# A change to a kernel

A Trainium2 kernel in raw Bass. Each change is traced through the code before it is run; then its result is given, and at the end why.

## The inputs

From the reference program:

~~~python
D_MODEL = 1024
BATCH = 1
SEQ = 512
DEPTH = 2
DEC_BATCH = 1
DEC_SEQ = 32
PAST_LEN = 128
CHUNK = 64
N_EVEN = (DEPTH + 1) // 2
N_ODD = DEPTH // 2
EPS = 1e-6
NEG_INF = -1e30
A_WIDTH = D_MODEL // 2
A_CONV = 3
B_HEADS = 8
B_KV_HEADS = 2
B_HEAD_DIM = 64
IDX_HEADS = 8
IDX_DIM = 32
TOPK_MAX = 256
Q_BLOCK = 128
REL_BUCKETS = 32
REL_MAX_DIST = 128
RNN_WIDTH = D_MODEL
RNN_BLOCKS = 8
RNN_BLOCK = RNN_WIDTH // RNN_BLOCKS
C_CONV = 4
RG_C = 8.0
MEM_LEN = 256
X_HEADS = 4
X_HEAD_DIM = D_MODEL // X_HEADS
D_FF = 2816
F_CONV = 3
EVEN_SIZES = (A_WIDTH, A_WIDTH, A_WIDTH, B_HEADS * B_HEAD_DIM, B_KV_HEADS * B_HEAD_DIM,
              B_KV_HEADS * B_HEAD_DIM, IDX_HEADS * IDX_DIM, IDX_DIM, IDX_HEADS)
EVEN_IN = 3 * A_WIDTH + B_HEADS * B_HEAD_DIM + 2 * B_KV_HEADS * B_HEAD_DIM + IDX_HEADS * IDX_DIM + IDX_DIM + IDX_HEADS
EVEN_OUT = A_WIDTH + B_HEADS * B_HEAD_DIM
kernel_name = "hybrid_streaming_conv_dsa_rglru_step"
~~~

The reference program's inputs, by name, type and shape:

~~~text
x_prompt: float32 [1, 512, 1024]
x_sample: float32 [1, 32, 1024]
cache_b_k: float32 [1, 1, 128, 2, 64]
cache_b_v: float32 [1, 1, 128, 2, 64]
cache_b_kidx: float32 [1, 1, 128, 32]
state_a_conv: float32 [1, 1, 2, 512]
state_c_conv: float32 [1, 1, 3, 1024]
state_c_h: float32 [1, 1, 1024]
state_ffn_conv: float32 [2, 1, 2, 2816]
cache_mem_k: float32 [2, 1, 256, 4, 256]
cache_mem_v: float32 [2, 1, 256, 4, 256]
mem_prompt: float32 [1, 256, 1024]
rel_table: float32 [32, 8]
g_mix: float32 [2, 1024]
w_in_even: float32 [1, 1024, 2600]
a_conv_w: float32 [1, 3, 512]
b_q_norm: float32 [1, 64]
b_k_norm: float32 [1, 64]
w_out_even: float32 [1, 1024, 1024]
w_in_odd: float32 [1, 1024, 2048]
c_conv_w: float32 [1, 4, 1024]
c_conv_b: float32 [1, 1024]
c_w_a: float32 [1, 8, 128, 128]
c_b_a: float32 [1, 1024]
c_w_i: float32 [1, 8, 128, 128]
c_b_i: float32 [1, 1024]
c_lambda: float32 [1, 1024]
w_out_odd: float32 [1, 1024, 1024]
g_mem: float32 [2, 1024]
g_x: float32 [2, 1024]
w_xq: float32 [2, 1024, 1024]
w_xk: float32 [2, 1024, 1024]
w_xv: float32 [2, 1024, 1024]
x_q_norm: float32 [2, 256]
x_k_norm: float32 [2, 256]
w_xo: float32 [2, 1024, 1024]
g_ffn: float32 [2, 1024]
w_up: float32 [2, 1024, 5632]
f_conv_w: float32 [2, 3, 2816]
f_conv_b: float32 [2, 2816]
w_down: float32 [2, 2816, 1024]
~~~

## The kernel

This version passes the check below. Parts that the changes do not touch are left out, as marked.

~~~python
import math
from contextlib import ExitStack
import numpy as np
import concourse.bass as bass
from concourse import mybir
P = 128
PROMPT, GAP, SAMPLE = 512, 4, 32
SS = PROMPT + GAP
T = SS + SAMPLE
H = T // 2
D, KT = 1024, 8
PAST = 128
DEPTH = 2
HEADS, HD, IDX_HEADS, IDX_DIM = 8, 64, 8, 32
XHEADS, MEM = 4, 256
FF_T, HALF_T = 22, 11
KEYS = PROMPT + PAST + SAMPLE
EPS = 1e-6
NEG = -1e30
TAKEN = -3e38
CHUNK_MAX = HALF_T * P
F32 = mybir.dt.float32
F32R = mybir.dt.float32r
BF16 = mybir.dt.bfloat16
ALU = mybir.AluOpType
ACT = mybir.ActivationFunctionType
AXX = mybir.AxisListType.X
PAR_FIELDS = [("g_mix", 16), ("g_x", 16), ("g_ffn", 16), ("g_mem", 16), ("xq", 4), ("xk", 4), ("bq", 1),
              ("bk", 1), ("a_w", 12), ("c_w", 32), ("c_b", 8), ("ba", 8), ("bi", 8), ("lam", 8),
              ("f_w", 132), ("f_b", 44), ("a_hist", 16), ("c_hist", 32), ("f_hist", 176), ("h0", 8), ("eps", 1)]
PAR = {}
# ... lines 32 to 35 left out
PAR_COLS = _at
A_TILES = 4
EVEN_HEAD = 9
PHASES = [("in_even", EVEN_HEAD + 5 * A_TILES, 1024), ("mv0", 8, 1024), ("out_even", 8, 1024),
# ... lines 40 to 44 left out
C0, T0, COLS = {}, {}, []
_c = _t = 0
for _name, _n, _cols in PHASES:
    C0[_name], T0[_name] = _c, _t
# ... lines 49 to 51 left out
N_CHUNKS, N_EVICTS = _c, _t
MK_AT = [[("in_even", EVEN_HEAD + 5 * (_m // 2) + 1 + 2 * (_m % 2)) for _m in range(8)], [("gate", 2 * _m) for _m in range(8)]]
MKC = [[C0[_p] + _i for _p, _i in _row] for _row in MK_AT]
MKT = [[T0[_p] + _i for _p, _i in _row] for _row in MK_AT]
DVE_LO = range(C0["mv0"] + 2, C0["mv0"] + 8)
QTILES = [(128 * j, 128, 0, 128 * (j + 1), 0 if j == 0 else 16) for j in range(4)] + [(SS, SAMPLE, PROMPT, PAST + SAMPLE, 5)]
TOPK_TILES = [1, 2, 3, 4]
SC_OFF = {1: 0, 2: 256, 3: 640, 4: 1152}
MB_OFF = {0: 0, 1: 128, 2: 384, 3: 768, 4: 1280}
BIAS_OFF = {0: 384, 1: 256, 2: 128, 3: 0, 4: 256}
IDX_STEPS = [(j, h) for j in TOPK_TILES for h in range(IDX_HEADS)]
TOPK_ROUNDS = [(j, r) for j in TOPK_TILES for r in range(QTILES[j][4])]
UNITS = [(j, n, t) for j in range(5) for n in range(2) for t in range(4)]
STD_USES = [("n", 0), ("m", 0)] + [("h", u) for u in range(9)] + [("n", 1)] + [("h", u) for u in range(9, 13)] + [
    ("n", 2), ("n", 3)] + [("h", u) for u in range(13, 17)] + [("n", 4)] + [("h", u) for u in range(17, 21)] + [("n", 5)]
HN0 = {"in_even": 0, "mk0": 5, "xq0": 9, "mk1": 13, "xq1": 17}
READS = {"in_even": 0, "xq0": 1, "up0a": 2, "in_odd": 3, "xq1": 4, "up1a": 5}
FEEDS = {"out_even": 1, "xo0": 2, "down0b": 3, "out_odd": 4, "xo1": 5}
XUNITS = [0, 1, 2, 4, 3]
HN_BEFORE = [0, 9, 13, 13, 17, 21]
GAIN = [("g_mix", 0), ("g_x", 0), ("g_ffn", 0), ("g_mix", 8), ("g_x", 8), ("g_ffn", 8)]
class Steps:
    def __init__(self):
        self.base, self.local = 0, 0
    def next(self):
        self.local += 1
        return self.base + self.local
    def enter(self, i, per_turn):
        self.saved, self.per_turn = self.base + self.local, per_turn
        self.base, self.local = self.saved + i * per_turn, 0
    def leave(self, turns):
        assert self.local == self.per_turn, (self.local, self.per_turn)
        self.base, self.local = self.saved + turns * self.per_turn, 0
def build(nc, a, o, scratch, bands):
    ctx = ExitStack()
    with ctx:
        def at(name, shape, dt, offset):
            return nc.alloc_sbuf_tensor_at(name, shape, dt, offset=offset)
        def size(shape, dt):
            n = 2 if dt == BF16 else 4
            for s in shape[1:]:
                n *= s
            return -(-n // 32) * 32
        def pack(start, limit, items):
            out = []
            for name, shape, dt in items:
                out.append(at(name, shape, dt, start))
                start += size(shape, dt)
            assert start <= limit, (items[0][0], start, limit)
            return out
        tile_b = size([P, T], F32)
        X_AT = 16512
        XHL_AT = X_AT + KT * T * 4
        HHL_AT = XHL_AT + 2 * KT * T * 4
        HALF_B = size([P, HALF_T, T], F32)
        W_AT = HHL_AT + 2 * HALF_B
        C_AT = W_AT + 6 * CHUNK_MAX * 4
        END = 229344
        X = at("X", [P, KT, T], F32, X_AT)
        XH, XL = pack(XHL_AT, HHL_AT, [("XH", [P, KT, T], F32R), ("XL", [P, KT, T], F32R)])
        HH, HL = pack(HHL_AT, W_AT, [("HH", [P, HALF_T, T], F32R), ("HL", [P, HALF_T, T], F32R)])
        HTAIL, LTAIL = HHL_AT + KT * T * 4, HHL_AT + HALF_B + KT * T * 4
        WRAW = pack(W_AT, C_AT, [("WRAW0", [P, CHUNK_MAX], F32), ("WRAW1", [P, CHUNK_MAX], F32)])
        WHI = pack(W_AT + 2 * CHUNK_MAX * 4, C_AT, [("WHI0", [P, CHUNK_MAX], F32R), ("WHI1", [P, CHUNK_MAX], F32R)])
        WLO = pack(W_AT + 4 * CHUNK_MAX * 4, C_AT, [("WLO0", [P, CHUNK_MAX], F32R), ("WLO1", [P, CHUNK_MAX], F32R)])
        consts = [("RSTD", [P, T], F32), ("PR", [P, PAR_COLS], F32), ("CST", [P, 512], F32), ("CSTB", [P, 256], BF16),
                  ("RM", [P, MEM], F32), ("RMC", [P, 2], F32), ("SP", [P, 8], F32), ("NSP", [P, 2, 8], F32),
                  ("SPT", [P, 4, 8], F32), ("HB", [P, 16], F32), ("GQ", [P, 1], F32),
                  ("FST", [P, FF_T, 4], F32), ("AST", [P, 4, 4], F32), ("CSTATE", [P, 8, 6], F32),
                  ("HST", [P, 8, 2], F32), ("STAT", [P, 4, 40], F32)]
        M_AT = C_AT + sum(size(s, d) for _, s, d in consts)
        RSTD, PR, CST, CSTB, RM, RMC, SP, NSP, SPT, HB, GQ, FST, AST, CSTATE, HST, STAT = pack(C_AT, M_AT, consts)
        IDENT, ONES_D, ONES_X, ONES_B = (CST[:, 128 * i:128 * i + 128] for i in range(4))
        S_AT = M_AT + 4 * 8192
        MK, MV, CK, CV = pack(M_AT, S_AT, [("MK", [P, 8, MEM], F32), ("MV", [P, 2, D], F32), ("CK", [P, 8, MEM], F32),
                                           ("CV", [P, 2, D], F32)])
        MRAW = at("MRAW", [P, 8, MEM], F32, M_AT)
        SQ, SQA, STD = pack(S_AT, END, [("SQ", [P, 2, T], F32), ("SQA", [P, T], F32), ("STD", [P, T], F32)])
        S2 = S_AT + size([P, 2, T], F32) + 2 * tile_b
        IQ, KI, WQ = pack(M_AT + 8192, M_AT + 2 * 8192, [("IQ", [P, 2, T], F32), ("KI", [P, KEYS], F32), ("WQ", [P, 5, 8], F32)])
# ... lines 132 to 134 left out
        EB = at("EB", [P, 8, 512], F32, M_AT + 2 * 8192)
        BT, OH, RT, MSQ = pack(M_AT + 2 * 8192, S_AT, [("BT", [8, 640], F32), ("OH", [32, 640], F32),
                                                       ("RT", [32, 8], F32), ("MSQ", [P, 8, MEM], F32)])
        LG = at("LG", [P, 3, 512], F32, HTAIL)
        UB, CB = pack(HTAIL, HHL_AT + HALF_B, [("UB", [P, 552], F32), ("CB", [P, T], F32)])
        RL, YC = pack(LTAIL, W_AT, [("RL", [P, 2, 512], F32), ("YC", [P, T], F32)])
        KWB = at("KWB", [P, T], F32, HTAIL + 2208)
        PTS = at("PTS", [P, 2, 4, 4, P], F32, XHL_AT)
        MH = [at("MH0", [P, 8, MEM], F32R, HHL_AT + A_TILES * T * 4), at("MH1", [P, 8, MEM], F32R, M_AT + 2 * 8192)]
        ML = [at("ML0", [P, 8, MEM], F32R, HHL_AT + HALF_B + A_TILES * T * 4), at("ML1", [P, 8, MEM], F32R, M_AT + 3 * 8192)]
        QX = at("QX", [P, 8, T], F32, S2)
        PX0, PX1 = at("PX0", [P, 4, MEM], F32, HTAIL), at("PX1", [P, 4, MEM], F32, LTAIL)
        PTX = at("PTX", [P, 2, 2, 512], F32, XHL_AT)
        GB, YB, GE, H32 = pack(S2, END, [("GB", [P, 552], F32), ("YB", [P, T], F32), ("GE", [P, T], F32),
                                         ("H32", [P, T], F32)])
        RB, RA, RCV = pack(S2, END, [("RB", [P, 8, T], F32), ("RA", [P, 2, T], F32), ("RCV", [P, 552], F32)])
        RG = at("RG", [P, 8, T], F32, HHL_AT)
        RM2, RU = pack(HTAIL, HHL_AT + HALF_B, [("RM2", [P, 2, T], F32), ("RU", [P, T], F32)])
        RIG = at("RIG", [P, 2, T], F32, LTAIL)
        XHf, HHf, MHf = XH[:].bitcast(F32), HH[:].bitcast(F32), [m[:].bitcast(F32) for m in MH]
        WHIf = [w[:].bitcast(F32) for w in WHI]
        PS = nc.alloc_psum_tensor("PS", [P, 2, 2, 512], F32)
        AX = nc.alloc_psum_tensor("AX", [P, 4, 512], F32)
        PSB = PS[:].rearrange("p s h n -> p (s h) n")
        def score_bank(s, h):
            return PS[:, s % 2, h, :] if s else AX[:, 2 + h, :]
        def sem(name):
            return ctx.enter_context(nc.semaphore(name))
        raw_landed = [sem("raw_landed0"), sem("raw_landed1")]
        hi_done, lo_done, chunk_done, evicted = sem("hi_done"), sem("lo_done"), sem("chunk_done"), sem("evicted")
# ... lines 165 to 168 left out
        v_step, pool_init = sem("v_step"), sem("pool_init")
        xh_ready, xl_ready, sq_ready, sq_summed = sem("xh_ready"), sem("xl_ready"), sem("sq_ready"), sem("sq_summed")
        ssq_done, std_ready, std_read = sem("ssq_done"), sem("std_ready"), sem("std_read")
        hn_sq, hn_sum, hn_mm, hn_std, hn_out = sem("hn_sq"), sem("hn_sum"), sem("hn_mm"), sem("hn_std"), sem("hn_out")
# ... lines 173 to 176 left out
        mb_ready, yc_ready, yh_even, yl_even = sem("mb_ready"), sem("yc_ready"), sem("yh_even"), sem("yl_even")
        qk_done, lg_ready, exp_done, p_ready = sem("qk_done"), sem("lg_ready"), sem("exp_done"), sem("p_ready")
        pt_done, pt_read, pv_done = sem("pt_done"), sem("pt_read"), sem("pv_done")
        xs_done, xnm, xexp, xp, xt_done = sem("xs_done"), sem("xnm"), sem("xexp"), sem("xp"), sem("xt_done")
        xt_read, xpv_done, xyh, xyl = sem("xt_read"), sem("xpv_done"), sem("xyh"), sem("xyl")
        gb_ready, gconv0, gconv, gelu_done = sem("gb_ready"), sem("gconv0"), sem("gconv"), sem("gelu_done")
        hh_ready, hl_ready = sem("hh_ready"), sem("hl_ready")
# ... lines 184 to 187 left out
        def par(name, i=0, n=1):
            if isinstance(i, int):
                return PR[:, PAR[name][0] + i:PAR[name][0] + i + n]
            return PR[:, bass.ds(i + PAR[name][0], n)]
        def halves(ap):
            return ap.rearrange("p (h n) -> p h n", h=2)
        LEN = {p[0]: p[1] for p in PHASES}
        def key_mean(u):
            return AX[:, 0, :] if u < HN0["mk1"] else PS[:, MKT[1][0] % 2, 1, :]
        block = ctx.enter_context(nc.Block())
        @block.sync
        def _(sp):
            def load(c, src, cols, parity):
                if not isinstance(c, int) or c >= 2:
                    sp.wait_ge(lo_done, c - 1)
                sp.dma_start(WRAW[parity][:, 0:cols], src).then_inc(raw_landed[parity], 16)
            def stream(ph, first=0, last=None):
                c0 = C0[ph] + first
                with sp.Fori(0, ((LEN[ph] if last is None else last) - first) // 2) as i:
                    for k in range(2):
                        src = a["w_" + ph][i * 2 + (first + k)] if ph != "gate" else (a["w_gx"], a["w_gate"])[k][i]
                        load(i * 2 + (c0 + k), src, COLS[c0 + k], (c0 + k) % 2)
            def store(dst, src):
                sp.dma_start(dst, src).then_inc(out_stored, 16)
                return 1
# ... lines 213 to 280 left out
            def lo(c, cols, parity):
                pool.wait_ge(hi_done, c + 1)
                pool.tensor_tensor(WLO[parity][:, 0:cols], WRAW[parity][:, 0:cols], WHIf[parity][:, 0:cols],
                                   ALU.subtract).then_inc(lo_done, 1)
            def unused_columns(first, last):
                pool.memset(HHf[:, first:last, PROMPT:SS], 0.0).then_inc(pool_init, 1)
                pool.memset(HL[:].bitcast(F32)[:, first:last, PROMPT:SS], 0.0).then_inc(pool_init, 1)
# ... lines 288 to 309 left out
        def _(act):
            def hi(c, parity, cols, turn):
                act.wait_ge(raw_landed[parity], turn * 16 + 16)
                if not isinstance(c, int) or c >= 2:
                    act.wait_ge(chunk_done, c - 1)
                act.activation(WHI[parity][:, 0:cols], WRAW[parity][:, 0:cols], ACT.Copy).then_inc(hi_done, 1)
            def ahead(c):
                if c + 2 < N_CHUNKS:
                    hi(c + 2, c % 2, COLS[c + 2], (c + 2) // 2)
            def norm_tile(norm, m, k):
                g, g0 = GAIN[norm]
                if not isinstance(m, int) or 8 * norm + m >= 2:
                    act.wait_ge(sq_summed, m + (8 * norm - 1))
                act.activation(XH[:, m, :], X[:, m, :], ACT.Copy, scale=par(g, m + g0)).then_inc(xh_ready, 1)
                act.activation(SQ[:, k, :], X[:, m, :], ACT.Square).then_inc(sq_ready, 1)
            def std_free(use):
                at_ = STD_USES.index(use)
                if at_:
                    act.wait_ge(std_read, at_)
            def std(norm):
                act.wait_ge(ssq_done, norm + 1)
                std_free(("n", norm))
                act.activation(halves(STD[:]), AX[:, 0:2, 0:H], ACT.Sqrt, bias=par("eps")).then_inc(std_ready, 1)
            def head_square(u, src, ready):
                act.wait_ge(evicted, ready)
                if u:
                    act.wait_ge(hn_mm, u)
                dst = SQ[:, 0, :] if u < 5 else SQ[:, :, 0:MEM] if src.shape[-1] == MEM else SQ[:]
                act.activation(dst, src, ACT.Square).then_inc(hn_sq, 1)
            def head_std(u, memory):
                act.wait_ge(hn_mm, u + 1)
                std_free(("h", u))
                out, src = (STD[:, 0:MEM], key_mean(u)[:, 0:MEM]) if memory else (halves(STD[:]), AX[:, 0:2, 0:H])
                act.activation(out, src, ACT.Sqrt, bias=par("eps")).then_inc(hn_std, 1)
            def residual(ph):
                norm, c0, t0 = FEEDS.get(ph), C0[ph], T0[ph]
                def tile(m, k):
                    if norm is not None:
                        act.wait_ge(evicted, m + (t0 + 1))
                        norm_tile(norm, m, k)
                with act.Fori(0, LEN[ph] // 2 - 1) as i:
                    for k in range(2):
                        c = c0 + 2 + k
                        hi(i * 2 + c, c % 2, COLS[c], i + c // 2)
                        tile(i * 2 + k, k)
                for m in (LEN[ph] - 2, LEN[ph] - 1):
                    ahead(c0 + m)
                    tile(m, m % 2)
            def memory_high(l, m):
                if m == 0:
                    act.wait_ge(mem_landed, 16 * (l + 1))
                act.activation(MH[l][:, m, :], MRAW[:, m, :], ACT.Copy, scale=par("g_mem", 8 * l + m)).then_inc(mh_ready, 1)
            def key_square(l, hd):
                head_square(HN0[f"mk{l}"] + hd, MK[:, 2 * hd:2 * hd + 2, :], MKT[l][2 * hd + 1] + 1)
# ... lines 364 to 402 left out
            def conv_high(t):
                act.wait_ge(yc_ready, t + 1)
                act.activation(HH[:, t, :], YC[:], ACT.Copy).then_inc(yh_even, 1)
# ... lines 406 to 439 left out
            def evict_o(j):
                q0, nq = QTILES[j][0:2]
                act.wait_ge(pv_done, 2 * j + 2)
                src = AX[:, 2 + j % 2, 0:512].rearrange("p (t q) -> p t q", t=4)[:, :, 0:nq]
                act.activation(HH[:, 4:8, q0:q0 + nq], src, ACT.Copy).then_inc(yh_even, 1)
            for s in range(len(UNITS) + 5):
                if s < len(UNITS):
# ... lines 447 to 449 left out
                    act.activation(LG[0:nq, s % 3, 0:nk], LG[0:nq, s % 3, 0:nk], ACT.Exp, scale=-1.0,
                                   bias=STAT[0:nq, 0, s:s + 1], accum_out=STAT[0:nq, 1, s:s + 1]).then_inc(exp_done, 1)
                if 2 <= s < len(UNITS) + 2:
                    evict_pt(s - 2)
# ... lines 454 to 456 left out
            def cross(l):
                c0, u0, t0 = C0[f"xq{l}"], HN0[f"xq{l}"], T0[f"xq{l}"]
                ahead(c0)
                std(READS[f"xq{l}"])
                b = 5 * l
                def exponentials(s):
                    nq, px = (P if XUNITS[s] < 4 else SAMPLE), (PX0, PX1)[s % 2]
                    act.wait_ge(xnm, b + s + 1)
                    if s >= 2:
                        act.wait_ge(xt_done, b + s - 1)
                    for i in range(4):
                        act.activation(px[0:nq, i, :], score_bank(s, i // 2)[0:nq, 256 * (i % 2):256 * (i % 2) + 256],
                                       ACT.Exp, scale=1.0 / 16, bias=STAT[0:nq, 2, 4 * s + i:4 * s + i + 1],
                                       accum_out=STAT[0:nq, 3, 4 * s + i:4 * s + i + 1]).then_inc(xexp, 1)
                for hd in range(XHEADS):
                    ahead(c0 + 2 * hd + 1)
                    head_square(u0 + hd, QX[:, 2 * hd:2 * hd + 2, :], t0 + 2 * hd + 2)
                    if hd == 2:
                        exponentials(0)
                    if hd < XHEADS - 1:
                        ahead(c0 + 2 * hd + 2)
                        head_std(u0 + hd, False)
                for s in range(1, 7):
                    if s < 5:
                        exponentials(s)
                    if s < 6:
                        v = s - 1
                        act.wait_ge(xt_done, b + v + 1)
                        if v >= 2:
                            act.wait_ge(xpv_done, b + v - 1)
                        if XUNITS[v] < 4:
                            act.activation(PTX[:, v % 2, :, :], AX[:, 0:2, :], ACT.Copy).then_inc(xt_read, 1)
                        else:
                            act.activation(PTX[:, v % 2, 0, 0:256], AX[:, 0, 0:256], ACT.Copy).then_inc(xt_read, 1)
                    if s == 1:
                        head_std(u0 + XHEADS - 1, False)
                    if s >= 2:
                        v, u = s - 2, XUNITS[s - 2]
                        act.wait_ge(xpv_done, b + v + 1)
                        if u < 4:
                            act.activation(HH[:, 2 * u:2 * u + 2, 0:PROMPT], AX[:, 2:4, :], ACT.Copy).then_inc(xyh, 1)
                        else:
                            act.activation(HH[:, 0:8, SS:T], AX[:, 2, 0:256].rearrange("p (m q) -> p m q", q=SAMPLE),
                                           ACT.Copy).then_inc(xyh, 1)
            def ffn_up(l, half):
                ph = f"up{l}{half}"
                c0, t0, f0 = C0[ph], T0[ph], HALF_T * "ab".index(half)
                q0 = FF_T * l + f0
                def tile(f, between):
                    act.wait_ge(gb_ready, f + (q0 + 1))
                    act.activation(YB[:], GB[:, 4:552], ACT.Identity, scale=par("f_w", f * 3 + (3 * q0 + 2)),
                                   bias=par("f_b", f + q0)).then_inc(gconv0, 1)
                    act.wait_ge(gconv, f + (q0 + 1))
                    act.activation(GE[:], YB[:], ACT.Gelu_apprx_tanh).then_inc(gelu_done, 1)
                    between()
                    act.wait_ge(evicted, f * 2 + (t0 + 2))
                    act.activation(HH[:, f, :], H32[:], ACT.Copy).then_inc(hh_ready, 1)
                ahead(c0)
                if half == "a":
                    std(READS[ph])
                tile(0, lambda: ahead(c0 + 1))
                with act.Fori(0, HALF_T - 2) as i:
                    hi(i * 2 + (c0 + 4), c0 % 2, 1024, i + (c0 + 4) // 2)
                    tile(i + 1, lambda: hi(i * 2 + (c0 + 5), (c0 + 1) % 2, 1024, i + (c0 + 5) // 2))
                ahead(c0 + 20)
                tile(HALF_T - 1, lambda: ahead(c0 + 21))
            def softplus():
                act.activation(SP[:], par("lam", 0, 8), ACT.Abs).then_inc(lam_a, 1)
                act.wait_ge(lam_a, 1)
                act.activation(SP[:], SP[:], ACT.Exp, scale=-1.0).then_inc(lam_a, 1)
# ... lines 527 to 589 left out
        def _(pe):
            def product(out, wh, wl, xh, xl, start, stop):
                for w, xs, first, last in ((wh, xh, start, False), (wh, xl, False, False), (wl, xh, False, stop)):
                    for dst, x in zip(out, xs):
                        ins = pe.matmul(dst, w, x, start=first, stop=last)
                return ins
            def chunk(c, parity, t, slot, kt, rh, rl, ready=None, base=0, skip=0):
# ... lines 597 to 599 left out
                for k in range(kt):
# ... lines 601 to 604 left out
                    ins = product([PS[:, slot, i, 0:c_.stop - c_.start] for i, c_ in enumerate(cut)],
                                  WHI[parity][:, w], WLO[parity][:, w], [rh[:, k, c_] for c_ in cut],
                                  [rl[:, k, c_] for c_ in cut], k == 0, k == kt - 1)
                ins.then_inc(chunk_done, 1)
            def linear(ph, kt, rh, rl, ready, base, behind_first=None, first=0):
                c0, t0, n = C0[ph], T0[ph], LEN[ph]
                for m in (0, 1):
                    chunk(c0 + m, (c0 + m) % 2, t0 + m, (t0 + m) % 2, kt, rh, rl, ready if m == 0 else None, base)
                    if m == 0 and behind_first:
                        behind_first()
                with pe.Fori(1, n // 2) as i:
                    for k in range(2):
                        chunk(i * 2 + (c0 + k), (c0 + k) % 2, i * 2 + (t0 + k), (t0 + k) % 2, kt, rh, rl)
            def mean_square(norm):
                pe.wait_ge(sq_summed, 8 * norm + 8)
                if HN_BEFORE[norm]:
                    pe.wait_ge(hn_std, HN_BEFORE[norm])
                for i in range(2):
                    ins = pe.matmul(AX[:, i, 0:H], ONES_D, SQA[:, i * H:(i + 1) * H], start=True, stop=True)
                ins.then_inc(ssq_done, 1)
            def head_mean(u):
                if u < 5:
                    pe.wait_ge(hn_sq, u + 1)
                    cuts, src, ones = [(0, H), (H, T)], SQ[:, 0, :], ONES_B
                else:
                    pe.wait_ge(hn_sum, u - 4)
                    cuts = [(0, MEM)] if 5 <= u < 9 or 13 <= u < 17 else [(0, H), (H, T)]
                    src, ones = SQA[:], ONES_X
                if u:
                    pe.wait_ge(hn_std, u)
                for i, (lo_, hi_) in enumerate(cuts):
                    out = key_mean(u) if cuts[0][1] == MEM else AX[:, i, :]
                    ins = pe.matmul(out[:, 0:hi_ - lo_], ones, src[:, lo_:hi_], start=True, stop=True)
                ins.then_inc(hn_mm, 1)
            c0, t0 = C0["in_even"], T0["in_even"]
            def even_chunk(i):
                chunk(c0 + i, (c0 + i) % 2, t0 + i, (t0 + i) % 2, KT, XH, XL, xl_ready if i == 0 else None, 0)
# ... lines 642 to 680 left out
            def key_chunk(l, m):
                c, t = MKC[l][m], MKT[l][m]
                chunk(c, c % 2, t, t % 2, KT, MH[l], ML[l], ml_ready if m == 0 else None, 8 * l, COLS[c] - 1024)
# ... lines 684 to 756 left out
            def cross(l):
# ... lines 758 to 760 left out
                def scores(s):
                    u = XUNITS[s]
                    if s == 0 and l:
                        pe.wait_ge(xyl, b)
                    if s == 1:
                        pe.wait_ge(evicted, t0 + 8)
                    if s >= 3:
                        pe.wait_ge(xexp, 4 * (b + s) - 4)
                    pe.wait_ge(hn_out, u0 + min(u, 3) + 1)
                    if u == 4:
                        pe.wait_ge(cache_landed, 32 * (l + 1))
                    for i in range(4):
                        bank, cols = score_bank(s, i // 2), slice(256 * (i % 2), 256 * (i % 2) + 256)
                        for d in range(2):
                            if u < 4:
                                ins = pe.matmul(bank[:, cols], QX[:, 2 * u + d, P * i:P * i + P], MK[:, 2 * u + d, :],
                                                start=d == 0, stop=d == 1)
                            else:
                                ins = pe.matmul(bank[0:SAMPLE, cols], QX[:, 2 * i + d, SS:T], CK[:, 2 * i + d, :],
                                                start=d == 0, stop=d == 1)
                    ins.then_inc(xs_done, 1)
                def turn(s):
                    px = (PX0, PX1)[s % 2]
                    pe.wait_ge(xp, b + s + 1)
                    if s:
                        pe.wait_ge(xt_read, b + s)
                    if s < 2:
                        pe.wait_ge(hn_std, u0 + 3 + s)
                    for i in range(4):
                        for mb in range(2):
                            if XUNITS[s] < 4:
                                ins = pe.transpose(AX[:, mb, P * i:P * i + P], px[:, i, P * mb:P * mb + P], IDENT)
                            else:
                                at_ = 32 * (2 * i + mb)
                                ins = pe.transpose(AX[:, 0, at_:at_ + 32], px[0:32, i, P * mb:P * mb + P], IDENT[0:32, 0:32])
                    ins.then_inc(xt_done, 1)
                def values(s):
                    u = XUNITS[s]
                    pe.wait_ge(xt_read, b + s + 1)
                    if s or l:
                        pe.wait_ge(xyl, b + s)
                    if u < 4:
                        for d in range(2):
                            for mb in range(2):
                                ins = pe.matmul(AX[:, 2 + d, :], MV[:, mb, P * (2 * u + d):P * (2 * u + d) + P],
                                                PTX[:, s % 2, mb, :], start=mb == 0, stop=mb == 1)
                    else:
                        for m in range(8):
                            for mb in range(2):
                                at_ = 32 * (2 * (m // 2) + mb)
                                ins = pe.matmul(AX[:, 2, 32 * m:32 * m + 32], CV[:, mb, P * m:P * m + P],
                                                PTX[:, s % 2, 0, at_:at_ + 32], start=mb == 0, stop=mb == 1)
                    ins.then_inc(xpv_done, 1)
                for m in range(8):
                    chunk(c0 + m, (c0 + m) % 2, t0 + m, (t0 + m) % 2, KT, XH, XL, xl_ready if m == 0 else None, 8 * norm)
                    if m == 0:
                        mean_square(norm)
                    if m in (2, 4, 6):
                        head_mean(u0 + m // 2 - 1)
                    if m == 5:
                        scores(0)
                scores(1)
                turn(0)
                scores(2)
                pe.wait_ge(xt_read, b + 1)
                head_mean(u0 + 3)
                values(0)
                turn(1)
                for s in range(3, 5):
# ... lines 830 to 868 left out
        def _(dve):
            steps = Steps()
            def link(ins):
                ins.then_inc(v_step, 1)
                dve.wait_ge(v_step, steps.next())
            def norm_tile(norm, m, k):
                g, g0 = GAIN[norm]
                dve.wait_ge(xh_ready, m + (8 * norm + 1))
                dve.scalar_tensor_tensor(XL[:, m, :], X[:, m, :], par(g, m + g0), XHf[:, m, :], ALU.mult,
                                         ALU.subtract).then_inc(xl_ready, 1)
                dve.wait_ge(sq_ready, m + (8 * norm + 1))
                if not isinstance(m, int) or 8 * norm + m:
                    dve.wait_ge(sq_summed, m + 8 * norm)
                dve.tensor_tensor(SQA[:], SQA[:], SQ[:, k, :], ALU.add).then_inc(sq_summed, 1)
            def zero_sum(norm):
                if norm:
                    dve.wait_ge(ssq_done, norm)
                    dve.wait_ge(hn_out, HN_BEFORE[norm])
                link(dve.memset(SQA[:], 0.0))
            def rstd(norm):
                dve.wait_ge(std_ready, norm + 1)
                dve.reciprocal(RSTD[:], STD[:]).then_inc(std_read, 1)
                dve.wait_ge(std_read, STD_USES.index(("n", norm)) + 1)
            def evict(c, t, slot, dst, wait=True):
                dve.wait_ge(chunk_done, c + 1)
                dve.tensor_tensor(halves(dst), PS[:, slot, :, 0:H], halves(RSTD[:]), ALU.mult).then_inc(evicted, 1)
            def head_sum(u, cols):
                dve.wait_ge(hn_sq, u + 1)
                dve.wait_ge(hn_out, u)
                dve.tensor_tensor(SQA[:, 0:cols], SQ[:, 0, 0:cols], SQ[:, 1, 0:cols], ALU.add).then_inc(hn_sum, 1)
            def head_rstd(u, cols):
                dve.wait_ge(hn_std, u + 1)
                if 0 < u < 5:
                    dve.wait_ge(hn_out, u)
                dve.reciprocal(SQA[:, 0:cols], STD[:, 0:cols]).then_inc(std_read, 1)
                dve.wait_ge(std_read, STD_USES.index(("h", u)) + 1)
            def memory_low(l, m):
                dve.wait_ge(mh_ready, 8 * l + m + 1)
                dve.scalar_tensor_tensor(ML[l][:, m, :], MRAW[:, m, :], par("g_mem", 8 * l + m), MHf[l][:, m, :], ALU.mult,
                                         ALU.subtract).then_inc(ml_ready, 1)
# ... lines 909 to 922 left out
            def even(i, dst):
                evict(c0 + i, t0 + i, (t0 + i) % 2, dst)
# ... lines 925 to 971 left out
            def topk(n):
                for _ in range(min(n, len(rounds))):
                    j, r = rounds.pop(0)
                    nq, nk, turns = QTILES[j][1], QTILES[j][3], QTILES[j][4]
                    sc = SC[0:nq, SC_OFF[j]:SC_OFF[j] + nk]
                    link(dve.max(M8[0:nq, :], sc))
                    link(dve.match_replace(sc, M8[0:nq, :], sc, TAKEN))
                    if r == turns - 1:
                        dve.tensor_scalar(MB[0:nq, MB_OFF[j]:MB_OFF[j] + nk], sc, TAKEN * 0.5, NEG, ALU.is_gt,
                                          ALU.mult).then_inc(mb_ready, 1)
            def key_tile(l, m):
                dve.wait_ge(chunk_done, MKC[l][m] + 1)
                dve.tensor_tensor(MK[:, m, :], PS[:, MKT[l][m] % 2, 0, 0:MEM], RM[:], ALU.mult).then_inc(evicted, 1)
            def key_head(l, hd):
                head_rstd(HN0[f"mk{l}"] + hd, MEM)
                for d in range(2):
                    ins = dve.scalar_tensor_tensor(MK[:, 2 * hd + d, :], MK[:, 2 * hd + d, :], par("xk", 2 * l + d),
                                                   SQA[:, 0:MEM], ALU.mult, ALU.mult)
                ins.then_inc(hn_out, 1)
            def memory_values(l, ch):
                dve.wait_ge(chunk_done, C0[f"mv{l}"] + 4 * ch + 4)
                for mb in range(2):
                    ins = dve.tensor_scalar(MV[:, mb, 512 * ch:512 * ch + 512], PS[:, (T0[f"mv{l}"] + ch) % 2, mb, :],
                                            RMC[:, mb:mb + 1], None, ALU.mult)
                ins.then_inc(evicted, 1)
            def conv_low(t):
                dve.wait_ge(yh_even, t + 1)
                dve.tensor_tensor(HL[:, t, :], YC[:], HHf[:, t, :], ALU.subtract).then_inc(yl_even, 1)
                dve.wait_ge(yl_even, t + 1)
# ... lines 1001 to 1044 left out
            for s in range(len(UNITS) + 5):
# ... lines 1046 to 1063 left out
                if s >= 12 and (s - 12) % 8 == 0:
# ... lines 1065 to 1067 left out
                    src = AX[:, 2 + j % 2, 0:512].rearrange("p (t q) -> p t q", t=4)[:, :, 0:nq]
                    dve.tensor_tensor(HL[:, 4:8, q0:q0 + nq], src, HHf[:, 4:8, q0:q0 + nq], ALU.subtract).then_inc(yl_even, 1)
            def residual(ph):
                c0, t0, norm = C0[ph], T0[ph], FEEDS.get(ph)
                if norm is not None:
                    zero_sum(norm)
                with dve.Fori(0, LEN[ph] // 2) as i:
                    for k in range(2):
                        m = i * 2 + k
                        dve.wait_ge(chunk_done, m + (c0 + 1))
                        dve.tensor_tensor(halves(X[:, m, :]), PS[:, (t0 + k) % 2, :, 0:H], halves(X[:, m, :]), ALU.add).then_inc(evicted, 1)
                        if norm is not None:
                            dve.wait_ge(evicted, m + (t0 + 1))
                            norm_tile(norm, m, k)
            residual("out_even")
            def cross(l):
                c0, t0, u0 = C0[f"xq{l}"], T0[f"xq{l}"], HN0[f"xq{l}"]
                rstd(READS[f"xq{l}"])
                def query_head(hd):
                    head_rstd(u0 + hd, T)
                    for d in range(2):
                        ins = dve.scalar_tensor_tensor(QX[:, 2 * hd + d, :], QX[:, 2 * hd + d, :], par("xq", 2 * l + d),
                                                       SQA[:], ALU.mult, ALU.mult)
                    ins.then_inc(hn_out, 1)
                b = 5 * l
                def normalise(s):
                    nq, px = (P if XUNITS[s] < 4 else SAMPLE), (PX0, PX1)[s % 2]
                    dve.wait_ge(xexp, 4 * (b + s) + 4)
                    rs = STAT[0:nq, 3, 4 * s:4 * s + 4]
                    link(dve.reciprocal(rs, rs))
                    dve.tensor_tensor(px[0:nq, :, :], px[0:nq, :, :], rs.unsqueeze(2).to_broadcast([nq, 4, MEM]),
                                      ALU.mult).then_inc(xp, 1)
                def maximum(s):
                    nq = P if XUNITS[s] < 4 else SAMPLE
                    dve.wait_ge(xs_done, b + s + 1)
                    src = (PS[0:nq, s % 2, :, :] if s else AX[0:nq, 2:4, :]).rearrange("p h (i n) -> p (h i) n", i=2)
                    nm = STAT[0:nq, 2, 4 * s:4 * s + 4]
                    link(dve.tensor_reduce(nm, src, AXX, ALU.max, negate=True))
                    dve.tensor_scalar(nm, nm, 1.0 / 16, None, ALU.mult).then_inc(xnm, 1)
                def low_part(s):
                    u = XUNITS[s]
                    dve.wait_ge(xyh, b + s + 1)
                    if u < 4:
                        dve.tensor_tensor(HL[:, 2 * u:2 * u + 2, 0:PROMPT], AX[:, 2:4, :], HHf[:, 2 * u:2 * u + 2, 0:PROMPT],
                                          ALU.subtract).then_inc(xyl, 1)
                    else:
                        dve.tensor_tensor(HL[:, 0:8, SS:T], AX[:, 2, 0:256].rearrange("p (m q) -> p m q", q=SAMPLE),
                                          HHf[:, 0:8, SS:T], ALU.subtract).then_inc(xyl, 1)
                for hd in range(XHEADS):
                    evict(c0 + 2 * hd, t0 + 2 * hd, (t0 + 2 * hd) % 2, QX[:, 2 * hd, :])
                    if hd == 3:
                        normalise(0)
                    elif hd:
                        query_head(hd - 1)
                    evict(c0 + 2 * hd + 1, t0 + 2 * hd + 1, (t0 + 1) % 2, QX[:, 2 * hd + 1, :])
                    if hd == 3:
                        query_head(2)
                    head_sum(u0 + hd, T)
                    if hd == 2:
                        maximum(0)
                maximum(1)
                for s in range(2, 8):
                    if s < 6:
                        normalise(s - 1)
                    if s >= 3:
                        low_part(s - 3)
                    if s < 5:
                        maximum(s)
                    if s == 2:
                        query_head(XHEADS - 1)
            def ffn_up(l, half):
                ph = f"up{l}{half}"
                c0, t0, f0 = C0[ph], T0[ph], HALF_T * "ab".index(half)
                q0 = FF_T * l + f0
                if half == "a":
                    link(dve.memset(GB[:, 0:4], 0.0))
                    rstd(READS[ph])
                with dve.Fori(0, HALF_T) as f:
                    steps.enter(f, 2)
                    dve.wait_ge(chunk_done, f * 2 + (c0 + 1))
                    dve.tensor_tensor(halves(GB[:, 4:552]), PS[:, t0 % 2, :, 0:H], halves(RSTD[:]), ALU.mult).then_inc(evicted, 1)
                    dve.wait_ge(evicted, f * 2 + (t0 + 1))
                    dve.tensor_copy(FST[:, f + f0, 0:2], GB[:, 2 + PROMPT:4 + PROMPT])
                    dve.tensor_copy(FST[:, f + f0, 2:4], GB[:, 550:552])
                    dve.tensor_copy(GB[:, SS + 2:SS + 4], par("f_hist", f * 4 + 4 * q0, 2)).then_inc(gb_ready, 1)
                    dve.wait_ge(gconv0, f + (q0 + 1))
                    link(dve.scalar_tensor_tensor(YB[:], GB[:, 3:551], par("f_w", f * 3 + (3 * q0 + 1)), YB[:], ALU.mult, ALU.add))
                    dve.scalar_tensor_tensor(YB[:], GB[:, 2:550], par("f_w", f * 3 + 3 * q0), YB[:], ALU.mult,
                                             ALU.add).then_inc(gconv, 1)
                    dve.wait_ge(gelu_done, f + (q0 + 1))
                    link(dve.tensor_tensor(GE[:], GE[:], RSTD[:], ALU.mult))
                    dve.wait_ge(chunk_done, f * 2 + (c0 + 2))
                    dve.tensor_tensor(halves(H32[:]), PS[:, (t0 + 1) % 2, :, 0:H], halves(GE[:]), ALU.mult).then_inc(evicted, 1)
                    dve.wait_ge(hh_ready, f + (q0 + 1))
                    dve.tensor_tensor(HL[:, f, :], H32[:], HHf[:, f, :], ALU.subtract).then_inc(hl_ready, 1)
                steps.leave(HALF_T)
# ... lines 1164 to 1250 left out
def _feature_major(x, np_):
    return np_.ascontiguousarray(x.T.reshape(-1, P, x.shape[0]).transpose(1, 0, 2))
def _tokens_up(y, cols):
    return y[:, :, cols].transpose(2, 1, 0).reshape(-1, y.shape[0] * y.shape[1])
def _chunks(w, kt):
    k, m = w.shape
    return w.reshape(kt, P, m // P, P).transpose(2, 1, 0, 3).reshape(m // P, P, kt * P)
# ... lines 1258 to 1271 left out
def kernel(**inputs):
# ... lines 1273 to 1279 left out
    def tokens(prompt, sample):
        gap = zeros((GAP, prompt.shape[1]), np.float32)
        return _feature_major(cat([prompt, gap, sample], 0), np)
# ... lines 1283 to 1288 left out
    def cols(v):
        return v.reshape(-1, P).T
    def taps(w):
        return w.reshape(w.shape[0], -1, P).transpose(2, 1, 0).reshape(P, -1)
    def hist(s):
        s = cat([s, zeros((4 - s.shape[0], s.shape[1]), np.float32)], 0)
        return taps(s)
# ... lines 1296 to 1339 left out
    ins = {k: nc.dram_tensor(f"in_{k}", v.shape, mybir.dt.from_np(v.dtype), kind="ExternalInput").ap()
# ... lines 1341 to 1344 left out
    outs = {k: nc.dram_tensor(f"out_{k}", s, F32, kind="ExternalOutput").ap() for k, s in shapes.items()}
    scratch = nc.dram_tensor("bias_vectors", (8, 640), F32, kind="Internal").ap()
    bands = nc.dram_tensor("bias_bands", (HEADS, P, 512), F32, kind="Internal").ap()
# ... lines 1348 to 1350 left out
    def state(s, first, n):
        return s[:, :, first:first + n].transpose(2, 1, 0).reshape(1, 1, n, -1)
# ... lines 1353 to 1365 left out
~~~

## The check

Each version is built for the chip and then run in the instruction-level simulator with its race detector on. The run must end, and the outputs must be finite and agree with the reference within bounds. A version can fail by a data race, a semaphore race, a deadlock, NaN or inf, wrong values, a read of memory that it has not written, or a refusal by the build. The simulator fills memory that was never written with NaN and refuses most reads of bytes that still belong to an earlier tile. The race detector takes semaphore waits and drains, with what follows from them, as order. Queue order serves between TensorE's matmuls and transposes, except in the row-tile case below; on another engine it does not order a compute instruction's write after an earlier compute instruction's read, whatever the distance. It also counts as data races, when nothing orders them, two engines on one PSUM bank and 32-partition quadrant, reads included; two matmuls from different row tiles of one tiling mode into one bank and quadrant; and two Pool instructions in which different Q7 cores both read or both write the same 16 partitions, the cores being counted from each operand's start partition. A wait on an engine's compute instruction covers its earlier compute instructions. Most reads of SBUF or PSUM bytes last written under another tensor's name are refused, padding included.

## Change 1, to the kernel above

~~~diff
--- before.py
+++ after.py
@@ -22,6 +22,7 @@
 F32 = mybir.dt.float32
 F32R = mybir.dt.float32r
 BF16 = mybir.dt.bfloat16
+I32 = mybir.dt.int32
 ALU = mybir.AluOpType
 ACT = mybir.ActivationFunctionType
 AXX = mybir.AxisListType.X
@@ -62,8 +63,11 @@
 IDX_STEPS = [(j, h) for j in TOPK_TILES for h in range(IDX_HEADS)]
 TOPK_ROUNDS = [(j, r) for j in TOPK_TILES for r in range(QTILES[j][4])]
 UNITS = [(j, n, t) for j in range(5) for n in range(2) for t in range(4)]
-STD_USES = [("n", 0), ("m", 0)] + [("h", u) for u in range(9)] + [("n", 1)] + [("h", u) for u in range(9, 13)] + [
-    ("n", 2), ("n", 3)] + [("h", u) for u in range(13, 17)] + [("n", 4)] + [("h", u) for u in range(17, 21)] + [("n", 5)]
+STD_USES = [("n", 0), ("m", 0)] + [("h", u) for u in range(9)] + [("n", 2), ("n", 3)] + [
+    ("h", u) for u in range(13, 17)] + [("n", 5)]
+STD_NORMS = [0, 2, 3, 5]
+XNORMS = [1, 4]
+XCOL = 400
 HN0 = {"in_even": 0, "mk0": 5, "xq0": 9, "mk1": 13, "xq1": 17}
 READS = {"in_even": 0, "xq0": 1, "up0a": 2, "in_odd": 3, "xq1": 4, "up1a": 5}
 FEEDS = {"out_even": 1, "xo0": 2, "down0b": 3, "out_odd": 4, "xo1": 5}
@@ -118,9 +122,10 @@
                   ("RM", [P, MEM], F32), ("RMC", [P, 2], F32), ("SP", [P, 8], F32), ("NSP", [P, 2, 8], F32),
                   ("SPT", [P, 4, 8], F32), ("HB", [P, 16], F32), ("GQ", [P, 1], F32),
                   ("FST", [P, FF_T, 4], F32), ("AST", [P, 4, 4], F32), ("CSTATE", [P, 8, 6], F32),
-                  ("HST", [P, 8, 2], F32), ("STAT", [P, 4, 40], F32)]
+                  ("HST", [P, 8, 2], F32), ("STAT", [P, 4, 40], F32),
+                  ("XE", [P, 5], F32), ("RS", [P, XHEADS, 5], F32), ("RT5", [P, 2, 5], F32)]
         M_AT = C_AT + sum(size(s, d) for _, s, d in consts)
-        RSTD, PR, CST, CSTB, RM, RMC, SP, NSP, SPT, HB, GQ, FST, AST, CSTATE, HST, STAT = pack(C_AT, M_AT, consts)
+        RSTD, PR, CST, CSTB, RM, RMC, SP, NSP, SPT, HB, GQ, FST, AST, CSTATE, HST, STAT, XE, RS, RT5 = pack(C_AT, M_AT, consts)
         IDENT, ONES_D, ONES_X, ONES_B = (CST[:, 128 * i:128 * i + 128] for i in range(4))
         S_AT = M_AT + 4 * 8192
         MK, MV, CK, CV = pack(M_AT, S_AT, [("MK", [P, 8, MEM], F32), ("MV", [P, 2, D], F32), ("CK", [P, 8, MEM], F32),
@@ -177,6 +182,7 @@
         mb_ready, yc_ready, yh_even, yl_even = sem("mb_ready"), sem("yc_ready"), sem("yh_even"), sem("yl_even")
         qk_done, lg_ready, exp_done, p_ready = sem("qk_done"), sem("lg_ready"), sem("exp_done"), sem("p_ready")
         pt_done, pt_read, pv_done = sem("pt_done"), sem("pt_read"), sem("pv_done")
+        xe_ready = sem("xe_ready")
         xs_done, xnm, xexp, xp, xt_done = sem("xs_done"), sem("xnm"), sem("xexp"), sem("xp"), sem("xt_done")
         xt_read, xpv_done, xyh, xyl = sem("xt_read"), sem("xpv_done"), sem("xyh"), sem("xyl")
         gb_ready, gconv0, gconv, gelu_done = sem("gb_ready"), sem("gconv0"), sem("gconv"), sem("gelu_done")
@@ -189,6 +195,9 @@
             if isinstance(i, int):
                 return PR[:, PAR[name][0] + i:PAR[name][0] + i + n]
             return PR[:, bass.ds(i + PAR[name][0], n)]
+        def query_scale(s):
+            u = XUNITS[s]
+            return RS[:, u, 0:4] if u < 4 else RS[:, :, 4]
         def halves(ap):
             return ap.rearrange("p (h n) -> p h n", h=2)
         LEN = {p[0]: p[1] for p in PHASES}
@@ -330,6 +339,14 @@
                 act.wait_ge(ssq_done, norm + 1)
                 std_free(("n", norm))
                 act.activation(halves(STD[:]), AX[:, 0:2, 0:H], ACT.Sqrt, bias=par("eps")).then_inc(std_ready, 1)
+            def query_tile(l, hd, d):
+                m = 2 * hd + d
+                src = PS[:, (T0[f"xq{l}"] + m) % 2, :, 0:H]
+                act.wait_ge(chunk_done, C0[f"xq{l}"] + m + 1)
+                act.activation(halves(QX[:, m, :]), src, ACT.Copy, scale=par("xq", 2 * l + d))
+                if d == 0:
+                    act.wait_ge(*((hn_sum, HN0[f"xq{l}"] + hd - 5) if hd else (sq_summed, 8 * READS[f"xq{l}"] + 8)))
+                act.activation(halves(SQ[:, d, :]), src, ACT.Square).then_inc(evicted, 1)
             def head_square(u, src, ready):
                 act.wait_ge(evicted, ready)
                 if u:
@@ -457,7 +474,6 @@
             def cross(l):
                 c0, u0, t0 = C0[f"xq{l}"], HN0[f"xq{l}"], T0[f"xq{l}"]
                 ahead(c0)
-                std(READS[f"xq{l}"])
                 b = 5 * l
                 def exponentials(s):
                     nq, px = (P if XUNITS[s] < 4 else SAMPLE), (PX0, PX1)[s % 2]
@@ -466,16 +482,16 @@
                         act.wait_ge(xt_done, b + s - 1)
                     for i in range(4):
                         act.activation(px[0:nq, i, :], score_bank(s, i // 2)[0:nq, 256 * (i % 2):256 * (i % 2) + 256],
-                                       ACT.Exp, scale=1.0 / 16, bias=STAT[0:nq, 2, 4 * s + i:4 * s + i + 1],
+                                       ACT.Exp, scale=query_scale(s)[0:nq, i:i + 1], bias=STAT[0:nq, 2, 4 * s + i:4 * s + i + 1],
                                        accum_out=STAT[0:nq, 3, 4 * s + i:4 * s + i + 1]).then_inc(xexp, 1)
                 for hd in range(XHEADS):
+                    query_tile(l, hd, 0)
                     ahead(c0 + 2 * hd + 1)
-                    head_square(u0 + hd, QX[:, 2 * hd:2 * hd + 2, :], t0 + 2 * hd + 2)
+                    query_tile(l, hd, 1)
+                    if hd < XHEADS - 1:
+                        ahead(c0 + 2 * hd + 2)
                     if hd == 2:
                         exponentials(0)
-                    if hd < XHEADS - 1:
-                        ahead(c0 + 2 * hd + 2)
-                        head_std(u0 + hd, False)
                 for s in range(1, 7):
                     if s < 5:
                         exponentials(s)
@@ -488,8 +504,6 @@
                             act.activation(PTX[:, v % 2, :, :], AX[:, 0:2, :], ACT.Copy).then_inc(xt_read, 1)
                         else:
                             act.activation(PTX[:, v % 2, 0, 0:256], AX[:, 0, 0:256], ACT.Copy).then_inc(xt_read, 1)
-                    if s == 1:
-                        head_std(u0 + XHEADS - 1, False)
                     if s >= 2:
                         v, u = s - 2, XUNITS[s - 2]
                         act.wait_ge(xpv_done, b + v + 1)
@@ -619,9 +633,22 @@
                 pe.wait_ge(sq_summed, 8 * norm + 8)
                 if HN_BEFORE[norm]:
                     pe.wait_ge(hn_std, HN_BEFORE[norm])
+                if norm in XNORMS:
+                    token_means(XCOL, ONES_D).then_inc(ssq_done, 1)
+                    return
                 for i in range(2):
                     ins = pe.matmul(AX[:, i, 0:H], ONES_D, SQA[:, i * H:(i + 1) * H], start=True, stop=True)
                 ins.then_inc(ssq_done, 1)
+            def token_means(col, ones):
+                for i, (q0, nq) in enumerate([(0, P), (P, P), (2 * P, P), (3 * P, P), (SS, SAMPLE)]):
+                    ins = pe.matmul(AX[0:nq, 0, col + i:col + i + 1], SQA[:, q0:q0 + nq], ones[:, 0:1], start=True, stop=True)
+                return ins
+            def query_mean(u, l, hd):
+                if hd == 0:
+                    pe.wait_ge(xe_ready, l + 1)
+                pe.wait_ge(hn_sum, u - 4)
+                pe.wait_ge(hn_std, u)
+                token_means(XCOL + 5 + 5 * hd, ONES_X).then_inc(hn_mm, 1)
             def head_mean(u):
                 if u < 5:
                     pe.wait_ge(hn_sq, u + 1)
@@ -816,14 +843,14 @@
                     if m == 0:
                         mean_square(norm)
                     if m in (2, 4, 6):
-                        head_mean(u0 + m // 2 - 1)
+                        query_mean(u0 + m // 2 - 1, l, m // 2 - 1)
                     if m == 5:
                         scores(0)
                 scores(1)
                 turn(0)
                 scores(2)
                 pe.wait_ge(xt_read, b + 1)
-                head_mean(u0 + 3)
+                query_mean(u0 + 3, l, 3)
                 values(0)
                 turn(1)
                 for s in range(3, 5):
@@ -884,16 +911,18 @@
                 if norm:
                     dve.wait_ge(ssq_done, norm)
                     dve.wait_ge(hn_out, HN_BEFORE[norm])
+                if norm in XNORMS:
+                    dve.memset(AX[:, 0, XCOL:XCOL + 25], 0.0)
                 link(dve.memset(SQA[:], 0.0))
             def rstd(norm):
-                dve.wait_ge(std_ready, norm + 1)
+                dve.wait_ge(std_ready, STD_NORMS.index(norm) + 1)
                 dve.reciprocal(RSTD[:], STD[:]).then_inc(std_read, 1)
                 dve.wait_ge(std_read, STD_USES.index(("n", norm)) + 1)
             def evict(c, t, slot, dst, wait=True):
                 dve.wait_ge(chunk_done, c + 1)
                 dve.tensor_tensor(halves(dst), PS[:, slot, :, 0:H], halves(RSTD[:]), ALU.mult).then_inc(evicted, 1)
             def head_sum(u, cols):
-                dve.wait_ge(hn_sq, u + 1)
+                dve.wait_ge(hn_sq, u + 1 if u < 9 else u - 3)
                 dve.wait_ge(hn_out, u)
                 dve.tensor_tensor(SQA[:, 0:cols], SQ[:, 0, 0:cols], SQ[:, 1, 0:cols], ALU.add).then_inc(hn_sum, 1)
             def head_rstd(u, cols):
@@ -1082,13 +1111,29 @@
             residual("out_even")
             def cross(l):
                 c0, t0, u0 = C0[f"xq{l}"], T0[f"xq{l}"], HN0[f"xq{l}"]
-                rstd(READS[f"xq{l}"])
-                def query_head(hd):
-                    head_rstd(u0 + hd, T)
-                    for d in range(2):
-                        ins = dve.scalar_tensor_tensor(QX[:, 2 * hd + d, :], QX[:, 2 * hd + d, :], par("xq", 2 * l + d),
-                                                       SQA[:], ALU.mult, ALU.mult)
+                norm = READS[f"xq{l}"]
+                def query_sum(hd):
+                    dve.wait_ge(evicted, t0 + 2 * hd + 2)
+                    dve.wait_ge(*((hn_mm, u0 + hd) if hd else (ssq_done, norm + 1)))
+                    dve.tensor_tensor(SQA[:], SQ[:, 0, :], SQ[:, 1, :], ALU.add).then_inc(hn_sum, 1)
+                def token_eps():
+                    dve.tensor_scalar(XE[:], AX[:, 0, XCOL:XCOL + 5], EPS, EPS * MEM, ALU.add, ALU.mult).then_inc(xe_ready, 1)
+                    dve.wait_ge(xe_ready, l + 1)
+                def query_rsqrt(hd):
+                    u, y, v, t = u0 + hd, RS[:, hd, :], RT5[:, 0, :], RT5[:, 1, :]
+                    col = XCOL + 5 + 5 * hd
+                    dve.wait_ge(hn_mm, u + 1)
+                    dve.scalar_tensor_tensor(v, AX[:, 0, col:col + 5], float(MEM), XE[:], ALU.mult, ALU.add).then_inc(hn_std, 1)
+                    dve.wait_ge(hn_std, u + 1)
+                    link(dve.tensor_scalar(y.bitcast(I32), v.bitcast(I32), -0.5, 1597463007.0, ALU.mult, ALU.add))
+                    for turn in range(3):
+                        link(dve.scalar_tensor_tensor(t, y, -0.5, v, ALU.mult, ALU.mult))
+                        link(dve.tensor_tensor(t, t, y, ALU.mult))
+                        ins = dve.scalar_tensor_tensor(y, t, 1.5, y, ALU.add, ALU.mult)
+                        if turn < 2:
+                            link(ins)
                     ins.then_inc(hn_out, 1)
+                    dve.wait_ge(hn_out, u + 1)
                 b = 5 * l
                 def normalise(s):
                     nq, px = (P if XUNITS[s] < 4 else SAMPLE), (PX0, PX1)[s % 2]
@@ -1103,7 +1148,7 @@
                     src = (PS[0:nq, s % 2, :, :] if s else AX[0:nq, 2:4, :]).rearrange("p h (i n) -> p (h i) n", i=2)
                     nm = STAT[0:nq, 2, 4 * s:4 * s + 4]
                     link(dve.tensor_reduce(nm, src, AXX, ALU.max, negate=True))
-                    dve.tensor_scalar(nm, nm, 1.0 / 16, None, ALU.mult).then_inc(xnm, 1)
+                    dve.tensor_tensor(nm, nm, query_scale(s)[0:nq, :], ALU.mult).then_inc(xnm, 1)
                 def low_part(s):
                     u = XUNITS[s]
                     dve.wait_ge(xyh, b + s + 1)
@@ -1114,17 +1159,15 @@
                         dve.tensor_tensor(HL[:, 0:8, SS:T], AX[:, 2, 0:256].rearrange("p (m q) -> p m q", q=SAMPLE),
                                           HHf[:, 0:8, SS:T], ALU.subtract).then_inc(xyl, 1)
                 for hd in range(XHEADS):
-                    evict(c0 + 2 * hd, t0 + 2 * hd, (t0 + 2 * hd) % 2, QX[:, 2 * hd, :])
                     if hd == 3:
                         normalise(0)
-                    elif hd:
-                        query_head(hd - 1)
-                    evict(c0 + 2 * hd + 1, t0 + 2 * hd + 1, (t0 + 1) % 2, QX[:, 2 * hd + 1, :])
-                    if hd == 3:
-                        query_head(2)
-                    head_sum(u0 + hd, T)
+                    query_sum(hd)
+                    if hd == 0:
+                        token_eps()
                     if hd == 2:
                         maximum(0)
+                    if hd < 3:
+                        query_rsqrt(hd)
                 maximum(1)
                 for s in range(2, 8):
                     if s < 6:
@@ -1134,7 +1177,7 @@
                     if s < 5:
                         maximum(s)
                     if s == 2:
-                        query_head(XHEADS - 1)
+                        query_rsqrt(XHEADS - 1)
             def ffn_up(l, half):
                 ph = f"up{l}{half}"
                 c0, t0, f0 = C0[ph], T0[ph], HALF_T * "ab".index(half)
~~~

### Trace

1. Hunks, in order.
- `I32` is defined.
- `STD_USES` loses norms 1 and 4 and heads 9-12 and 17-20. `STD_NORMS`, `XNORMS` and `XCOL = 400` appear.
- `XE`, `RS` and `RT5` join `consts`; semaphore `xe_ready` and `query_scale` are added.
- ACT gains `query_tile` (reads PS; writes QX, SQ; increments `evicted`) and loses `std`, `head_square` and `head_std` in `cross`. The Exp scale becomes a pointer.
- PE gains `token_means` and `query_mean`, writing AX bank 0, columns 400-424.
- DVE zeroes those columns in `zero_sum`, re-indexes `std_ready` and `hn_sq`, and replaces `evict`, `head_sum` and `query_head` by `query_sum`, `token_eps` and `query_rsqrt`. `maximum` multiplies by RS.

2. Space. The new tensors take 32 + 96 + 64 = 192 bytes. PAR has 559 columns, so PR takes 2240 bytes. The old constants total 9696, the new 9888. C_AT = 151168, so M_AT = 161056, S_AT = 193824 and S2 = 202624. RB + RA + RCV = 17536 + 4384 + 2208 ends at 226752, under 229344. Lines 132 to 134 also place tensors and are left out; their total cannot be formed.

3. Algebra. With raw product r, token mean square a and head mean square m, the old query is r/sqrt(m + eps(a + eps)) times the gain, then 1/16. XE = (a + EPS)·EPS·256 and v = 256m + XE, so rsqrt(v) carries the 1/16 as well. It is positive, so `maximum` may scale the negated maximum afterwards. The seed is 1597463007 - bits/2, computed in fp32. Rounding moves it by at most about a hundred units in the last place. Results near 1e9 fit int32. Each Newton turn computes t = -0.5·y·v·y, then y(t + 1.5). From an error near 3.4%, three turns reach about fp32 accuracy. Values agree.

4. Operands. `token_means` puts SQA[:, 128 tokens] stationary and one column of ones moving: out [nq,1], fp32, one bank. The old code used ONES_D stationary to give the same mean in every row, so column 0 carries it. DVE reads PSUM in one input only; all partitions start at 0. The immediates of these arithmetic ops are fp32, which the Trainium skill gives whatever the dtype of the other scalar. RS[:, :, 4] is a strided [P,4] view, with slices [32,1] for ACT.

5. Are rows 32-127 of the sample column ever NaN? The matmul at i = 4 writes only rows 0-31. `start=True` clears bits and not data, as the Trainium skill's PSUM page states, so the zeros from `dve.memset(AX[:, 0, XCOL:XCOL + 25], 0.0)` survive for XE and heads 0-2. Head 3 is different: `turn(0)` transposes over columns 0-511 of bank 0 first. Column 424 then holds probabilities, finite and nonnegative, on all 128 rows. v is at least 2.56e-10, and its root is finite. Those rows are never used, since unit 4 takes `[0:nq]` with nq = 32.

6. Does the memset meet another engine on bank 0? Norm 1: DVE has already produced the last attention low part from `evict_o(4)`'s output, and that ACT copy follows its transposed-probability evictions in the loop. The exact waits (1065-1067, `evict_pt`) are partly left out. PE then runs out_even into PS, and `mean_square` waits `sq_summed` 16, which comes after the memset. Norm 4 waits `ssq_done` 4 and `hn_out` 17; earlier work in the odd block is unseen. The printed lines show no conflict.

7. Bank 0 during `cross`, layer 0, u0 = 9. PE increments `ssq_done` to 2; DVE waits 2 in `query_sum(0)`, then `token_eps` reads 400-404. `query_mean(9)` waits `xe_ready` 1. DVE reads column 405 on after `hn_mm` 10 and sets `hn_std` 10; `query_mean(10)` waits 10. `turn(0)` waits `hn_std` 12, the end of head 2's read. `query_mean(12)` waits `xt_read` 1, and `turn(1)` waits `hn_std` 13. Every PE write is behind the DVE or ACT read before it.

8. SQ and SQA. ACT's first Square waits `sq_summed` 16, so norm 1 has read SQ. Head 1 waits `hn_sum` 9+1-5 = 5, the count after u = 9 (four from the key heads, one more); head 3 waits 7. `query_sum(1)` overwrites SQA after `hn_mm` 10, when PE has read it. After the last head, could `norm_tile(2, 0)` overwrite SQ early, as its own wait is only `sq_summed` 15? `residual` waits `evicted` from xo0 on DVE first, after `query_sum(3)`. That closes it.

9. QX. ACT's Copy carries no increment, but the following Square increments `evicted`, and a wait on it covers the Copy. DVE waits `evicted` t0+2, then reaches `hn_out` 10, which `scores(0)` waits. The PS slot is released only after the Square, the second read. QX's old bytes: ACT waited out_even's last `evicted` before `cross`, so DVE's earlier work is behind it.

10. Is `evicted`, now incremented by ACT, mixed with DVE increments? ACT awaits `evicted` for the last out_even tile before its own. Afterwards DVE waits t0+8 in `query_sum(3)` before evicting xo0. `hn_std` moves from ACT to DVE after DVE waited 9 in the key heads. It moves back at u = 13 once PE has waited 13 before `hn_mm` 14. Both handovers are ordered.

11. Counts. `hn_sq` has 9 after u = 8; u = 13 waits 10 by `u - 3`, and u = 16 waits 13. `std_ready` rises for norms 0, 2, 3, 5; the index gives 1, 2, 3, 4. `STD_USES` puts n2 at 11, n3 at 12 and h13 at 13, matching std_read's remaining increments. RSTD lacks norm 1, but its only readers in `cross` were the removed evictions.

12. Deadlock walk. ACT at hd = 2 evicts tiles 4 and 5, then Exp(0) waits `xnm`. DVE has `query_sum(2)` (`hn_mm` 11 from PE at m = 4), then `maximum(0)`, whose scores PE issued at m = 5 behind `hn_out` 10. ACT proceeds; PE's chunks 6 and 7 need `evicted` t0+5 and t0+6, both given. DVE's `query_rsqrt(2)` gets `hn_mm` 12 at m = 6. `normalise(0)`, `query_sum(3)` (t0+8), `maximum(1)`, `turn(0)`, `scores(2)`, `xt_read` 1, `query_mean(12)` and `query_rsqrt(3)` follow in that order. `turn(1)` needs `hn_std` 13 and xp 2, both earlier on DVE. No cycle.

13. DVE hazards inside `query_rsqrt`: v is awaited through `hn_std`; y, t and each turn are linked; the last write is awaited through `hn_out`. So RT5 is free for the next head. `maximum(3)` for unit 4 runs at s = 3, after head 3's rsqrt at s = 2. ACT's Exp reads RS after `xnm`, which covers those writes.

14. Weighing: no fault is found. The riskiest new access is PE's reuse of AX bank 0 against DVE's column reads, closed by `pe.wait_ge(hn_std, u)` and the `hn_std` wait in `turn`. Unseen placements and the int32 seed remain small doubts. The forecast is a pass.

Verdict before the run: it passes the check (chance of passing: 82 in 100).

### Result

The version passed the check. It also gave the right result on a Trainium2 chip.

## Why change 1 passed

A near version failed with a data race:

~~~text
PsumBankConflict: PSUM bank conflict (core 0): PE WRITE(AX) and the earlier DVE READ(AX) both use PSUM bank 4, partitions 0-31, and nothing orders them: the earlier instruction is DVE instruction #481 and engine PE is only synchronized with DVE instructions through #480.
Prior Instruction I-11000 : DVE TensorScalarPtr out=[dt.float32@XE_76_set:[[5, 128], [1, 5]]] in=[dt.float32@AX_set+400:[[2048, 128], [1, 5]], 0.000001, 0.000256] op0=AluOpType.add reverse0=False op1=AluOpType.mult reverse1=False apply_transpose=False is_tensor_scalar_addr=False is_scalar_tensor_tensor=False is_tensor_tensor_scan=False negate_second_output=False  update:S[v_step]++1
[cut]
~~~

From that version to this one:

~~~diff
--- before.py
+++ after.py
@@ -183,4 +183,5 @@
         qk_done, lg_ready, exp_done, p_ready = sem("qk_done"), sem("lg_ready"), sem("exp_done"), sem("p_ready")
         pt_done, pt_read, pv_done = sem("pt_done"), sem("pt_read"), sem("pv_done")
+        xe_ready = sem("xe_ready")
         xs_done, xnm, xexp, xp, xt_done = sem("xs_done"), sem("xnm"), sem("xexp"), sem("xp"), sem("xt_done")
         xt_read, xpv_done, xyh, xyl = sem("xt_read"), sem("xpv_done"), sem("xyh"), sem("xyl")
@@ -643,5 +644,7 @@
                     ins = pe.matmul(AX[0:nq, 0, col + i:col + i + 1], SQA[:, q0:q0 + nq], ones[:, 0:1], start=True, stop=True)
                 return ins
-            def query_mean(u, hd):
+            def query_mean(u, l, hd):
+                if hd == 0:
+                    pe.wait_ge(xe_ready, l + 1)
                 pe.wait_ge(hn_sum, u - 4)
                 pe.wait_ge(hn_std, u)
@@ -841,5 +844,5 @@
                         mean_square(norm)
                     if m in (2, 4, 6):
-                        query_mean(u0 + m // 2 - 1, m // 2 - 1)
+                        query_mean(u0 + m // 2 - 1, l, m // 2 - 1)
                     if m == 5:
                         scores(0)
@@ -848,5 +851,5 @@
                 scores(2)
                 pe.wait_ge(xt_read, b + 1)
-                query_mean(u0 + 3, 3)
+                query_mean(u0 + 3, l, 3)
                 values(0)
                 turn(1)
@@ -1115,5 +1118,6 @@
                     dve.tensor_tensor(SQA[:], SQ[:, 0, :], SQ[:, 1, :], ALU.add).then_inc(hn_sum, 1)
                 def token_eps():
-                    link(dve.tensor_scalar(XE[:], AX[:, 0, XCOL:XCOL + 5], EPS, EPS * MEM, ALU.add, ALU.mult))
+                    dve.tensor_scalar(XE[:], AX[:, 0, XCOL:XCOL + 5], EPS, EPS * MEM, ALU.add, ALU.mult).then_inc(xe_ready, 1)
+                    dve.wait_ge(xe_ready, l + 1)
                 def query_rsqrt(hd):
                     u, y, v, t = u0 + hd, RS[:, hd, :], RT5[:, 0, :], RT5[:, 1, :]
~~~

The tightest spot is PSUM bank 0 of `AX` at head 0 of `cross`. DVE's `token_eps` reads columns 400-404 there, and PE's first `query_mean` writes columns 405-409 of the same bank.

In layer 0, PE's other waits do not cover that read. `pe.wait_ge(hn_sum, u - 4)` asks for 5, given by `query_sum(0)`, which DVE issues just before `token_eps`. `pe.wait_ge(hn_std, u)` asks for 9, reached in the key heads. The line that orders the write is `pe.wait_ge(xe_ready, l + 1)`, met by the increment on the read itself.

The near version had only `link(...)` there, so the read raised `v_step` and PE had no wait on it. Its message names the TensorScalarPtr writing `XE`, instruction #481, with PE synchronized only through #480, likely `query_sum(0)`.

Columns do not matter. The message states the conflict by bank and partitions, and the Trainium skill's PSUM page says two engines on one bank and 32-partition quadrant collide even at different addresses. Later heads are ordered by `hn_std`, now incremented by DVE's own read of the head's columns.

The passing version ran correctly on a chip; the near one there: not run.

The trace in hindsight. The forecast was right. Step 7 decided it: it names "`query_mean(9)` waits `xe_ready` 1", the wait that the near version lacked.

Step 14 is false where it says the reuse is "closed by `pe.wait_ge(hn_std, u)` and the `hn_std` wait in `turn`". For the first write u is 9, a value the key heads already reached, so only `xe_ready` orders it after the read in `token_eps`.

The other counts recompute, including M_AT = 161056 and `hn_sum` 5 and 7. Step 2's unseen placements, step 6's partly left-out attention waits and step 12's `evicted` waits in `chunk` rested on left-out lines. The result settles those and the int32 seed for this check and the chip run.

To carry over. When a PSUM bank is shared by several small results, check that each engine's access is ordered after every other engine's earlier accesses, reads included, to the same bank and 32-partition quadrant, whatever the columns. Test whether a counting wait such as `hn_std` at the first head was already met by earlier work.
